# A change to a kernel

A Trainium2 kernel in raw Bass. Each change is traced through the code before it is run; then its result is given, and at the end why.

## The inputs

From the reference program:

~~~python
D_MODEL = 1024
BATCH = 1
SEQ = 512
DEPTH = 1
CTX_LEN = 256
GRID_W = 64
EPS = 1e-6
DN_HEADS = 8
DN_DK = 128
DN_DV = 128
DN_QK = DN_HEADS * DN_DK
DN_V = DN_HEADS * DN_DV
DN_CONV = 3
DN_CHUNK = 64
ATTN_HEADS = 8
ATTN_KV_HEADS = 2
ATTN_GROUP = ATTN_HEADS // ATTN_KV_HEADS
ATTN_DH = 128
ATTN_Q = ATTN_HEADS * ATTN_DH
ATTN_KV = ATTN_KV_HEADS * ATTN_DH
Q_BLOCK = 128
ROPE_THETA = 10000.0
ROPE_FREQS = ATTN_DH // 4
FFN_HIDDEN = 2816
FFN_RES_WEIGHT = 0.5
N_MOD = 9
IN_SIZES = (2 * DN_QK + DN_V, DN_V, 4 * DN_HEADS, ATTN_Q, 2 * ATTN_KV, 2 * D_MODEL)
IN_W = 2 * DN_QK + DN_V + DN_V + 4 * DN_HEADS + ATTN_Q + 2 * ATTN_KV + 2 * D_MODEL
kernel_name = 'hybrid_deltanet_gqa_macaron_prefix_block'
_drawn_inputs = setup_inputs
def setup_inputs(seed: int = 0) -> dict:
    key = jax.random.key(seed)
    ks = jax.random.split(key, 28)
    f32 = jnp.float32
    def nrm(i, shape, std):
        return std * jax.random.normal(ks[i], shape, f32)
    def gain(i, shape):
        return 1.0 + 0.1 * jax.random.normal(ks[i], shape, f32)
    dt = jnp.exp(jax.random.uniform(ks[15], (DEPTH, 2, DN_HEADS), f32, math.log(1e-3), math.log(1e-1)))
    return {
        'x': nrm(0, (BATCH, SEQ, D_MODEL), 1.0),
        'c': nrm(1, (BATCH, D_MODEL), 1.0),
        'ctx': nrm(2, (BATCH, CTX_LEN, D_MODEL), 1.0),
        'c_ctx': nrm(3, (D_MODEL,), 1.0),
        'w_mod': nrm(4, (DEPTH, D_MODEL, N_MOD * D_MODEL), 0.5 * D_MODEL ** -0.5),
        'b_mod': nrm(5, (DEPTH, N_MOD * D_MODEL), 0.01),
        'ffn1_pre': gain(6, (DEPTH, D_MODEL)),
        'ffn1_post': gain(7, (DEPTH, D_MODEL)),
        'ffn1_w_gu': nrm(8, (DEPTH, D_MODEL, 2 * FFN_HIDDEN), D_MODEL ** -0.5),
        'ffn1_w_down': nrm(9, (DEPTH, FFN_HIDDEN, D_MODEL), FFN_HIDDEN ** -0.5),
        'mix_pre': gain(10, (DEPTH, D_MODEL)),
        'mix_post': gain(11, (DEPTH, D_MODEL)),
        'w_in': nrm(12, (DEPTH, D_MODEL, IN_W), D_MODEL ** -0.5),
        'dn_conv': nrm(13, (DEPTH, DN_CONV, 2 * DN_QK + DN_V), DN_CONV ** -0.5),
        'dn_a_log': jnp.log(jax.random.uniform(ks[14], (DEPTH, 2, DN_HEADS), f32, 1.0, 16.0)),
        'dn_dt_bias': dt + jnp.log(-jnp.expm1(-dt)),
        'dn_out_norm': gain(16, (DEPTH, DN_DV)),
        'w_dn_out': nrm(17, (DEPTH, DN_V, D_MODEL), DN_V ** -0.5),
        'attn_q_norm': gain(18, (DEPTH, ATTN_DH)),
        'attn_k_norm': gain(19, (DEPTH, ATTN_DH)),
        'w_attn_out': nrm(20, (DEPTH, ATTN_Q, D_MODEL), ATTN_Q ** -0.5),
        'w_out': nrm(21, (DEPTH, D_MODEL, D_MODEL), D_MODEL ** -0.5),
        'ffn2_pre': gain(22, (DEPTH, D_MODEL)),
        'ffn2_post': gain(23, (DEPTH, D_MODEL)),
        'ffn2_w_gu': nrm(24, (DEPTH, D_MODEL, 2 * FFN_HIDDEN), D_MODEL ** -0.5),
        'ffn2_w_down': nrm(25, (DEPTH, FFN_HIDDEN, D_MODEL), FFN_HIDDEN ** -0.5),
    }
def setup_inputs(seed=0):
    import zlib
    import numpy as np
    out = dict(_drawn_inputs(seed))
    spreads = {}
    factors = {'b_mod': 3.823,
     'ffn1_post': 3.426,
     'attn_q_norm': 8.0,
     'attn_k_norm': 8.0,
     'ffn2_pre': 2.87,
     'ffn2_post': 3.91,
     'dn_out_norm': 3.493}
    for name, (base, spread) in spreads.items():
        noise = np.random.default_rng([zlib.crc32(name.encode()), seed]).standard_normal(out[name].shape)
        drawn = base * np.exp(spread * noise) if base else spread * noise
        out[name] = jnp.asarray(drawn.astype(out[name].dtype))
    for name, factor in factors.items():
        out[name] = (out[name] * factor).astype(out[name].dtype)
    return out
~~~

## The kernel

This version passes the check below. Parts that the changes do not touch are left out, as marked.

~~~python
import numpy as np
import concourse.bass as bass
from concourse import mybir
from concourse.alu_op_type import AluOpType as ALU
from contextlib import ExitStack
ACT = mybir.ActivationFunctionType
AX = mybir.AxisListType
F32 = mybir.dt.float32
F32R = mybir.dt.float32r
P = 128
D = 1024
KT = D // P
CTX, SEQ = 256, 512
T = CTX + SEQ
NC_CTX, NC_X = CTX // P, SEQ // P
NCH = NC_CTX + NC_X
EPS = 1e-6
H = 8
HKV = 2
DH = 128
HID = 2816 // P
FCH = [8, 8, 6]
RING = 4
N_FFN = 2 * HID + 3 * KT
B_FFN1 = 0
B_KV = B_FFN1 + N_FFN
B_Q = B_KV + 5
B_DN = B_Q + H
B_MERGE = B_DN + 4 * H
B_OUT = B_MERGE + 4 * KT
B_FFN2 = B_OUT + KT
NBLK = B_FFN2 + N_FFN
N_MOD = 72
N_MOD0 = 16
LEVELS = 7
V_PRE1, V_POST1, V_PREM, V_POSTM, V_PRE2, V_POST2 = range(0, 48, 8)
V_BMOD = 48
V_QN, V_KN, V_DN, V_ALOG, V_DT = range(V_BMOD + N_MOD, V_BMOD + N_MOD + 5)
V_C = V_DT + 1
NV = V_C + 2 * KT
G_CONV, G_BETA, G_GC, G_BEG, G_KD, G_DCY = 0, 9, 21, 33, 45, 57
NG = 69
class Blk:
    def __init__(self, base, it, j):
        at = base + j
        self.n = at + it * 4
        self.raw = at % RING
        self.pair = at % 2
        self.turn = at // 2 + it * 2
        self.load = at // RING + it
        self.base, self.it, self.j = base, it, j
    def ahead(self, d):
        return Blk(self.base, self.it, self.j + d)
def build(nc, W, WMOD, XT, VEC, CONV, CA, CB, OUT, XS, stop=None, dbg=None):
    ctx = ExitStack()
    with ctx:
        base0 = 16512
        def at(name, kb, shape, dt=F32):
            return nc.alloc_sbuf_tensor_at(name, [P] + shape, dt, offset=base0 + int(kb * 1024))
        def sem(name):
            return ctx.enter_context(nc.semaphore(name))
# ... lines 62 to 70 left out
        silc = at("silc", 84.5, [KT, 2])
# ... lines 72 to 75 left out
        ident, ones, tri_ge, tri_le, swap = (ca[:, i, :] for i in range(5))
# ... lines 77 to 79 left out
        X = at("X", 100, [KT, T])
        g_hi = at("g_hi", 124, [8, T], F32R)
        g_lo = at("g_lo", 148, [8, T], F32R)
        Y = at("Y", 172, [KT, T])
        sg = at("sg", 196, [T])
        gt = at("gt", 199, [T])
        w_mod0 = [at("w_mod0", 56, [4, KT * P])] + [at(f"w_mod{4 * i}", 132 + 16 * i, [4, KT * P]) for i in (1, 2, 3)]
        m_part = at("m_part", 203, [2, 2, P])
        n_sq = at("n_sq", 124, [2, T])
        n_acc = at("n_acc", 130, [T])
        n_rs = at("n_rs", 133, [T])
        n_t = at("n_t", 136, [2, T])
        n_t2 = at("n_t2", 142, [2, T])
        o_at = at("o_at", 100, [H, SEQ])
        a_kt = at("a_kt", 132, [HKV, T])
# ... lines 95 to 144 left out
        ps = ctx.enter_context(nc.psum_tensor("ps", [P, 8, 512], F32))
        S = {}
        def s(name):
            if name not in S:
                S[name] = sem(name)
            return S[name]
# ... lines 151 to 153 left out
        segs_all = [(0, CTX, 0), (CTX, T, 1)]
        segs_x = [(CTX, T, 1)]
        def bank(blk, seg):
            b = 2 * blk.pair + seg
            return ps[:, b, 0:(CTX, SEQ)[seg]]
        def half(x, lv, odd):
            n = 1 << lv
            return x.rearrange("p c (b e n) -> p c b e n", e=2, n=n)[:, :, :, odd, :]
        def halves(x, lv):
            return x.rearrange("p (c b n) -> p c b n", c=3, n=1 << lv)
        def loop(eng, iters, body, peel=False):
            if iters - peel > 0:
                with eng.Fori(0, iters - peel, 1) as it:
                    body(it)
            if peel:
                body(iters - 1)
        def all_read(eng, blocks):
            for p_ in range(2):
                eng.wait_ge(psum_read[p_], (blocks + 1 - p_) // 2 + 1)
        def ffn_parts(b0):
            b, hid = b0, 0
            for c, n in enumerate(FCH):
                yield "up", b, 2 * n, c, hid
                b += 2 * n
                yield "down", b, KT, c, hid
                b += KT
                hid += n
# ... lines 181 to 187 left out
        def _(sp):
            sp.dma_start(vec[:], VEC).then_inc(s("tables_loaded"), 16)
            for i in range(N_MOD0 // 4):
                sp.dma_start(w_mod0[i][:], WMOD[4 * i:4 * i + 4].rearrange("u p n -> p u n")).then_inc(s(f"mod0_loaded{i}"), 16)
                if i == 0:
                    sp.dma_start(X[:], XT.rearrange("(k p) t -> p k t", p=P)).then_inc(s("x_loaded"), 16)
            sp.dma_start(ca[:], CA).then_inc(s("ca_loaded"), 16)
            sp.dma_start(gall[:, :, 0:9], CONV).then_inc(s("conv_loaded"), 16)
            Wv = W.rearrange("b p (k n) -> b p k n", k=KT)
            for b in range(RING):
                sp.dma_start(raw[:, b], Wv[b]).then_inc(w_loaded[b], 16)
            def load(n, slot):
                sp.wait_ge(s("w_split"), n - RING + 1)
                sp.dma_start(raw[:, slot], Wv[bass.ds(n, 1)].rearrange("b p k n -> p (b k) n"))\
                  .then_inc(w_loaded[slot], 16)
            nload = {None: NBLK, "ffn1": B_KV + 2, "at": B_DN + 2, "dn": B_MERGE + 2}[stop]
            with sp.Fori(0, nload // RING - 1, 1) as it:
                for j in range(RING):
                    load(it * RING + (RING + j), j)
            for n in range(nload // RING * RING, nload):
                load(n, n % RING)
            if stop is None:
                sp.wait_ge(s("x_new"), 3 * KT)
                sp.dma_start(OUT.rearrange("(k p) t -> p k t", p=P), X[:, :, CTX:T]).then_inc(s("stored"), 16)
            else:
                name, val, src = dbg_src[stop]
                sp.wait_ge(s(name), val)
                sp.dma_start(dbg, src).then_inc(s("stored"), 16)
            sp.wait_ge(s("stored"), 16)
        @block.gpsimd
        def _(g):
# ... lines 219 to 227 left out
            with g.Fori(0, (N_MOD - N_MOD0) // 2 - 1, 1) as it:
                for u in range(2):
                    g.wait_ge(s("mod_part"), it * 2 + (u + 2))
                    g.dma_start(w_mod[:, u], Mv[bass.ds(it * 2 + (N_MOD0 + 2 + u), 1)].rearrange("b p k n -> p (b k) n"))\
                     .then_inc(wmod_loaded[u], 16)
            g.wait_ge(s("mod_part"), N_MOD - N_MOD0 + 1)
            g.dma_start(cb[:], CB).then_inc(s("cb_loaded"), 16)
            if stop == "ffn1":
# ... lines 236 to 239 left out
            def q_copies(it):
                g.wait_ge(s("o_at"), it * 4 + 1)
                for j in range(4):
                    g.wait_ge(s("at_rot"), it * 4 + (j + 3))
                    if j >= 2:
                        g.wait_ge(s("at_s"), it * 16 + 4 * (j - 1))
                    g.tensor_copy(a_q[:, j % 2, :], o_at[:, bass.ds(it * 4 + j, 1), :].rearrange("p a n -> p (a n)"))\
                     .then_inc(s("at_qc"), 1)
# ... lines 248 to 253 left out
            def bc(x):
                return x.unsqueeze(2).to_broadcast([P, x.shape[1], P])
# ... lines 256 to 258 left out
                def level(lv):
                    g.tensor_tensor(d_s[lv % 2][:, 1], d_l[:, 1], masks[:, 1, lv, :].unsqueeze(1).to_broadcast([P, NCH, P]),
                                    ALU.mult).then_inc(s("lvl1"), 1)
# ... lines 262 to 299 left out
        def _(a):
            zero, one, eps, eps_q = (small[:, i:i + 1] for i in range(4))
            def split(b):
                a.wait_ge(w_loaded[b.raw], (b.load + 1) * 16)
                a.activation(w_hi[:, b.pair], raw[:, b.raw], ACT.Copy).then_inc(s("w_hi"), 1)
            def step(b):
                a.wait_ge(s("gemm_done"), b.n + 1)
                if not (isinstance(b.n, int) and b.n + 2 >= NBLK):
                    split(b.ahead(2))
            def read_out(b, dst, seg_list, func=ACT.Copy):
                for lo, hi, sg_ in seg_list:
                    last = a.activation(dst(lo, hi), bank(b, sg_), func)
                last.then_inc(psum_read[b.pair], 1)
            def sumsq(r, src, lo):
                for k in range(KT):
                    if r or k >= 2:
                        a.wait_ge(s("sq_used"), KT * r + k - 1)
                    a.activation(n_sq[:, k % 2, lo:T], src(k), ACT.Square).then_inc(s("sq_ready"), 1)
                a.wait_ge(s("ss_ready"), r + 1)
                segs = segs_all if lo == 0 else segs_x
                for l, h_, sg_ in segs:
                    last = a.activation(n_rs[:, l:h_], ps[:, 4 + sg_, 0:h_ - l], ACT.Ln, bias=eps, scale=1.0 / D)
                last.then_inc(s("ln_ready"), 1)
                a.wait_ge(s("ln_ready"), r + 1)
                a.activation(n_rs[:, lo:T], n_rs[:, lo:T], ACT.Exp, scale=-0.5).then_inc(s("rstd"), 1)
            def pre_norm(r, p, lo):
                sumsq(r, lambda k: X[:, k, lo:T], lo)
                mi = (0, 3, 6)[p]
                for k in range(KT):
                    a.wait_ge(s("nrm_ready"), KT * p + k + 1)
                    if k >= 2:
                        a.wait_ge(s("h_ready"), KT * p + k - 1)
                    for l, h_, sg_ in (segs_all if lo == 0 else segs_x):
                        last = a.activation(n_t2[:, k % 2, l:h_], n_t[:, k % 2, l:h_], ACT.Identity,
                                            bias=mod[:, 8 * mi + k, sg_:sg_ + 1], scale=drv[:, 2 * p, k, sg_:sg_ + 1])
                    last.then_inc(s("h_full"), 1)
                    a.wait_ge(s("h_full"), KT * p + k + 1)
                    a.activation(h_hi[:, k, lo:T], n_t2[:, k % 2, lo:T], ACT.Copy).then_inc(s("h_rounded"), 1)
            def ffn(i, b0, seg_list, peel_last):
                lo = seg_list[0][0]
                for kind, b, n, c, hid in ffn_parts(b0):
                    lastpart = peel_last and kind == "down" and c == 2
                    def up(it):
                        for j in range(4):
                            blk = Blk(b, it, j)
                            step(blk)
                            if j % 2 == 0:
                                read_out(blk, lambda l, h_: sg[:, l:h_], seg_list, ACT.Silu)
                            else:
                                a.wait_ge(psum_read[blk.pair], blk.turn + 2)
                                p_ = it * 2 + j // 2
                                a.activation(g_hi[:, bass.ds(p_, 1), lo:T].rearrange("p a n -> p (a n)"), gt[:, lo:T],
                                             ACT.Copy).then_inc(s("g_rounded"), 1)
                    def down(it):
                        for j in range(4):
                            blk = Blk(b, it, j)
                            step(blk)
                            if c == 0:
                                read_out(blk, lambda l, h_: Y[:, bass.ds(it * 4 + j, 1), l:h_].rearrange("p a n -> p (a n)"),
                                         seg_list)
                    loop(a, n // 4, up if kind == "up" else down, lastpart)
            a.wait_ge(s("small_set"), 1)
            a.wait_ge(s("tables_loaded"), 16)
            a.activation(silc[:], vec[:, V_C:V_C + 2 * KT].rearrange("p (k c) -> p k c", c=2), ACT.Silu).then_inc(s("silc"), 1)
            split(Blk(0, 0, 0))
            split(Blk(0, 0, 1))
            a.wait_ge(s("x_loaded"), 16)
            pre_norm(0, 0, 0)
            ffn(0, B_FFN1, segs_all, False)
            all_read(a, B_FFN1 + N_FFN)
            sumsq(1, lambda k: Y[:, k, :], 0)
            a.wait_ge(s("x_new"), KT)
            if stop == "ffn1":
                return
            pre_norm(2, 1, 0)
            def item_norm(n, width):
                a.activation(a_sq[:, 0:width], a_raw[:, 0:width], ACT.Square).then_inc(s("at_sq"), 1)
                a.wait_ge(s("at_ss"), n + 1)
                if width == T:
                    a.activation(a_rs[:, 0:CTX], ps[:, 4, 0:CTX], ACT.Ln, bias=eps, scale=1.0 / DH)
                    a.activation(a_rs[:, CTX:T], ps[:, 5, 0:SEQ], ACT.Ln, bias=eps, scale=1.0 / DH).then_inc(s("at_ln"), 1)
                else:
                    a.activation(a_rs[:, 0:SEQ], ps[:, 4, 0:SEQ], ACT.Ln, bias=eps, scale=1.0 / DH).then_inc(s("at_ln"), 1)
                a.wait_ge(s("at_ln"), n + 1)
                a.activation(a_rs[:, 0:width], a_rs[:, 0:width], ACT.Exp, scale=-0.5).then_inc(s("at_rs"), 1)
# ... lines 385 to 421 left out
            def q_rstd(n, sl):
                a.wait_ge(s("at_ss"), n + 3)
                a.activation(q_rs[sl], ps[:, 4 + sl, 0:SEQ], ACT.Ln, bias=eps, scale=1.0 / DH).then_inc(s("at_ln"), 1)
                a.wait_ge(s("at_ln"), n + 3)
                a.activation(q_rs[sl], q_rs[sl], ACT.Exp, scale=-0.5).then_inc(s("at_rs"), 1)
            def queries(it):
                for j in range(4):
                    n = it * 4 + j
                    blk = Blk(B_Q, it, j)
                    step(blk)
                    a.wait_ge(s("at_nrm"), n + 1)
                    a.activation(q_raw[j % 2], bank(blk, 1), ACT.Copy).then_inc(psum_read[blk.pair], 1)
                    a.wait_ge(psum_read[blk.pair], blk.turn + 2)
                    a.activation(q_sq[j % 2], q_raw[j % 2], ACT.Square).then_inc(s("at_sq"), 1)
                    if j:
                        q_rstd(it * 4 + (j - 1), (j - 1) % 2)
                q_rstd(it * 4 + 3, 1)
# ... lines 439 to 445 left out
                def evac_pt(i):
                    a.wait_ge(s("at_tr"), it * 16 + (i + 1))
                    t = i % 4
                    a.activation(a_pt[i // 4 % 2][:, :, P * t:P * t + P].rearrange("p (b c) n -> p b c n", b=2),
                                 ps[:, 0:2, 0:384].rearrange("p b (c n) -> p b c n", c=3), ACT.Copy)\
                     .then_inc(s("at_pt"), 1)
                def out_head(j):
                    n = it * 4 + j
                    a.wait_ge(s("at_pv"), n + 1)
                    a.activation(o_at[:, bass.ds(n, 1), :].rearrange("p a n -> p (a n)"), ps[:, 2 + j % 2, 0:SEQ], ACT.Copy)\
                     .then_inc(s("o_at"), 1)
# ... lines 457 to 472 left out
            def take(b):
                a.wait_ge(s("gemm_done"), b.n + 1)
                if b.j:
                    a.wait_ge(s("conv"), b.it * 3 + b.j)
                    a.activation(d_up[:, 1:CTX + 1], bank(b, 0), ACT.Copy)
                a.activation(d_up[:, CTX + 3:T + 3], bank(b, 1), ACT.Copy).then_inc(psum_read[b.pair], 1)
                split(b.ahead(2))
# ... lines 480 to 543 left out
            for src, dst in ((o_dn, odn_hi), (o_at, oat_hi)):
                a.activation(dst[:], src[:], ACT.Copy).then_inc(s("o_rounded"), 1)
            def merge(it):
                for j in range(4):
                    blk = Blk(B_MERGE, it, j)
                    step(blk)
                    dst = (m_a[:], m_s[:, 0, :], m_b[:], m_s[:, 1, :])[j]
                    if j < 2:
                        a.wait_ge(s("merged"), it + 1)
                    if j == 2:
                        a.wait_ge(s("gated"), it * 2 + 1)
                    read_out(blk, lambda l, h_: dst, segs_x, ACT.Sigmoid if j % 2 else ACT.Copy)
                a.wait_ge(s("merged"), it + 2)
                a.activation(m_hi[:, bass.ds(it, 1), :].rearrange("p a n -> p (a n)"), m_b[:], ACT.Copy).then_inc(s("m_rounded"), 1)
            loop(a, KT, merge)
            def out_proj(it):
                for j in range(4):
                    blk = Blk(B_OUT, it, j)
                    step(blk)
                    read_out(blk, lambda l, h_: Y[:, bass.ds(it * 4 + j, 1), l:h_].rearrange("p a n -> p (a n)"), segs_x)
            a.wait_ge(s("gemm_done"), B_OUT)
            loop(a, KT // 4, out_proj)
            all_read(a, B_OUT + KT)
            sumsq(3, lambda k: Y[:, k, CTX:T], CTX)
            a.wait_ge(s("x_new"), 2 * KT)
            pre_norm(4, 2, CTX)
            ffn(1, B_FFN2, segs_x, True)
            all_read(a, NBLK)
            sumsq(5, lambda k: Y[:, k, CTX:T], CTX)
        @block.vector
        def _(v):
            def split(b):
                v.wait_ge(s("w_hi"), b.n + 1)
                v.tensor_tensor(w_lo[:, b.pair], raw[:, b.raw], w_hi[:, b.pair].bitcast(F32), ALU.subtract)\
                 .then_inc(s("w_split"), 1)
            def step(b):
                if not (isinstance(b.n, int) and b.n + 2 >= NBLK):
                    split(b.ahead(2))
            def mod_part(done, load, slot):
                v.wait_ge(wmod_loaded[slot], (load + 1) * 16)
                v.wait_ge(s("mod_fold"), done + 1)
                for k in range(KT):
                    for c in range(2):
# ... lines 587 to 592 left out
                        if k < KT - 1:
                            x.then_inc(s("mod_acc"), 1)
                x.then_inc(s("mod_part"), 1)
            def mod_sums(u0, u1, bank_):
                bias = vec[:, V_BMOD + u0:V_BMOD + u1].unsqueeze(2).to_broadcast([P, u1 - u0, 2])
                v.tensor_tensor(mod[:, u0:u1, :], ps[:, bank_, 2 * u0:2 * u1].rearrange("p (u c) -> p u c", c=2), bias, ALU.add)\
                 .then_inc(s("mod_out"), 1)
            def derive(i, mi, vcol, add, mul):
                gain = vec[:, vcol:vcol + KT].unsqueeze(2).to_broadcast([P, KT, 2])
                return v.scalar_tensor_tensor(drv[:, i], mod[:, 8 * mi:8 * mi + 8, :], add if add else mul, gain,
                                              ALU.add if add else ALU.mult, ALU.mult)
            def rstd(r, lo):
                for k in range(KT):
                    v.wait_ge(s("sq_ready"), KT * r + k + 1)
                    if k == 0:
                        if r:
                            v.wait_ge(s("sq_used"), KT * r)
                        v.tensor_copy(n_acc[:, lo:T], n_sq[:, 0, lo:T]).then_inc(s("sq_used"), 1)
                    else:
                        v.wait_ge(s("sq_used"), KT * r + k)
                        v.tensor_tensor(n_acc[:, lo:T], n_acc[:, lo:T], n_sq[:, k % 2, lo:T], ALU.add).then_inc(s("sq_used"), 1)
                v.wait_ge(s("rstd"), r + 1)
            def pre_norm(r, p, lo):
                rstd(r, lo)
                def low(k):
                    v.wait_ge(s("h_rounded"), KT * p + k + 1)
                    v.tensor_tensor(h_lo[:, k, lo:T], n_t2[:, k % 2, lo:T], h_hi[:, k, lo:T].bitcast(F32), ALU.subtract)\
                     .then_inc(s("h_ready"), 1)
                for k in range(KT):
                    if k >= 2:
                        v.wait_ge(s("h_full"), KT * p + k - 1)
                    v.tensor_tensor(n_t[:, k % 2, lo:T], X[:, k, lo:T], n_rs[:, lo:T], ALU.mult).then_inc(s("nrm_ready"), 1)
                    if k:
                        low(k - 1)
                low(KT - 1)
            def post_norm(r, p, lo):
                rstd(r, lo)
                v.wait_ge(s("h_ready"), KT * (p + 1))
                for k in range(KT):
                    if k >= 2:
                        v.wait_ge(s("x_new"), KT * p + k - 1)
                    v.tensor_tensor(n_t[:, k % 2, lo:T], Y[:, k, lo:T], n_rs[:, lo:T], ALU.mult).then_inc(s("yn"), 1)
                    v.wait_ge(s("yn"), KT * p + k + 1)
                    for l, h_, sg_ in (segs_all if lo == 0 else segs_x):
                        last = v.scalar_tensor_tensor(X[:, k, l:h_], n_t[:, k % 2, l:h_], drv[:, 2 * p + 1, k, sg_:sg_ + 1],
                                                      X[:, k, l:h_], ALU.mult, ALU.add)
                    last.then_inc(s("x_new"), 1)
                v.wait_ge(s("x_new"), KT * (p + 1))
            def ffn(i, b0, seg_list, peel_last, mod_from=None):
                lo = seg_list[0][0]
                u0 = mod_from
                pairs = i * HID
                ys = 2 * KT * i
                for kind, b, n, c, hid in ffn_parts(b0):
                    lastpart = peel_last and kind == "down" and c == 2
                    def up(it, b=b, hid=hid, u0=u0):
                        for j in range(4):
                            blk = Blk(b, it, j)
                            if j % 2 == 0:
                                step(blk)
                            else:
                                v.wait_ge(s("gemm_done"), blk.n + 1)
                                v.wait_ge(psum_read[1 - blk.pair], blk.ahead(-1).turn + 2)
                                v.wait_ge(s("g_ready"), it * 2 + (pairs + hid + j // 2 + 1))
                                for l, h_, sg_ in seg_list:
                                    last = v.tensor_tensor(gt[:, l:h_], sg[:, l:h_], bank(blk, sg_), ALU.mult)
                                last.then_inc(psum_read[blk.pair], 1)
                                step(blk)
                                p_ = it * 2 + j // 2
                                v.wait_ge(s("g_rounded"), it * 2 + (pairs + hid + j // 2 + 1))
                                v.tensor_tensor(g_lo[:, bass.ds(p_, 1), lo:T].rearrange("p a n -> p (a n)"), gt[:, lo:T],
                                                g_hi[:, bass.ds(p_, 1), lo:T].rearrange("p a n -> p (a n)").bitcast(F32),
                                                ALU.subtract).then_inc(s("g_ready"), 1)
                            if u0 is not None:
                                mod_part(it * 4 + (u0 + j), it * 2 + (u0 // 2 + j // 2), j % 2)
                    def down(it, b=b, c=c, u0=u0):
                        for j in range(4):
                            blk = Blk(b, it, j)
                            step(blk)
                            if c:
                                v.wait_ge(s("gemm_done"), blk.n + 1)
                                yk = Y[:, bass.ds(it * 4 + j, 1), :].rearrange("p a n -> p (a n)")
                                for l, h_, sg_ in seg_list:
                                    last = v.tensor_tensor(yk[:, l:h_], yk[:, l:h_], bank(blk, sg_), ALU.add)
                                last.then_inc(psum_read[blk.pair], 1)
                            if u0 is not None and j % 2:
                                mod_part(it * 2 + (u0 + j // 2), it + u0 // 2, j // 2)
                    if kind == "down" and c:
                        all_read(v, b - 2 * FCH[c])
                    loop(v, n // 4, up if kind == "up" else down, lastpart)
                    if u0 is not None:
                        u0 += n if kind == "up" else n // 2
                all_read(v, b0 + N_FFN)
            zero, one, eps, eps_q = (small[:, i:i + 1] for i in range(4))
            v.memset(zero, 0.0)
            v.memset(one, 1.0)
            v.memset(eps, EPS)
            v.memset(eps_q, EPS * DH).then_inc(s("small_set"), 1)
            v.wait_ge(s("tables_loaded"), 16)
            split(Blk(0, 0, 0))
            split(Blk(0, 0, 1))
            v.memset(m_part[:, 1], 0.0).then_inc(s("mod_part"), 1)
            v.wait_ge(s("mod_mm"), N_MOD0)
            mod_sums(0, N_MOD0, 7)
            v.wait_ge(s("mod_out"), 1)
            derive(0, 1, V_PRE1, 1.0, None).then_inc(s("drv"), 1)
            v.wait_ge(s("drv"), 1)
            pre_norm(0, 0, 0)
            ffn(0, B_FFN1, segs_all, False, 0)
            v.wait_ge(s("mod_fold"), N_MOD - N_MOD0 + 2)
            mod_sums(N_MOD0, N_MOD, 6)
            v.wait_ge(s("mod_out"), 2)
            derive(1, 2, V_POST1, None, 0.5)
            derive(2, 4, V_PREM, 1.0, None)
            derive(3, 5, V_POSTM, None, 1.0)
            derive(4, 7, V_PRE2, 1.0, None)
# ... lines 709 to 714 left out
            def item(n, width, gain, dst_x, dst_c=None, bufs=(a_raw, a_rs, a_n), bk=6):
# ... lines 716 to 727 left out
                v.wait_ge(s("at_t2"), n + 1)
                v.tensor_tensor(dst_x, a_t1[:], a_t2[:], ALU.add).then_inc(s("at_rot"), 1)
            v.wait_ge(s("cb_loaded"), 16)
            for j in range(2):
# ... lines 732 to 738 left out
            v.wait_ge(s("ba_bx"), 1)
            v.tensor_scalar(ba[32:48, :], ba[32:48, :], vec[32:48, V_DT:V_DT + 1], None, ALU.add).then_inc(s("ba_abs"), 1)
            v.wait_ge(s("ba_abs"), 1)
            v.scalar_tensor_tensor(bt[32:48, 0, :], ba[32:48, :], -1.0, ba[32:48, :], ALU.mult, ALU.max).then_inc(s("ba_abs"), 1)
            v.wait_ge(s("ba_e"), 1)
            v.tensor_scalar(bt[0:16, 1, :], bt[0:16, 0, :], 1.0, None, ALU.add).then_inc(s("ba_v"), 1)
            v.wait_ge(s("ba_v"), 1)
            v.reciprocal(bx[0:16, :], bt[0:16, 1, :])
            v.wait_ge(s("ba_e"), 4)
            v.scalar_tensor_tensor(bt[32:48, 1, :], ba[32:48, :], 0.0, bt[32:48, 0, :], ALU.max, ALU.add).then_inc(s("ba_v"), 1)
            v.wait_ge(s("ba_v"), 2)
            v.tensor_scalar(bx[32:48, :], bt[32:48, 1, :], small[32:48, 8:9], -1.0, ALU.mult, ALU.mult).then_inc(s("ba_bx"), 1)
# ... lines 751 to 756 left out
            def hc_of(t, d):
                return t[:, 48 * d:48 * d + 48].rearrange("p (c h) -> p h c", c=NCH)
# ... lines 759 to 778 left out
            def queries(it):
                def query(j):
                    n = it * 4 + j
                    item(n + 2, SEQ, vec[:, V_QN:V_QN + 1], o_at[:, bass.ds(n, 1), :].rearrange("p a n -> p (a n)"),
                         bufs=(q_raw[j % 2], q_rs[j % 2], q_n[j % 2]), bk=6 + j % 2)
                for j in range(4):
                    step(Blk(B_Q, it, j))
                    if j:
                        query(j - 1)
                query(3)
            loop(v, 2, queries)
            def heads(it):
                def normalise(i):
                    t = i % 4
                    v.wait_ge(s("at_p"), it * 16 + (i + 1))
                    v.reciprocal(a_m[:, 2, t:t + 1], a_m[:, 2, t:t + 1]).then_inc(s("at_rc"), 1)
                    v.wait_ge(s("at_rc"), it * 16 + (i + 1))
                    v.tensor_scalar(a_p[:, i % 2, :], a_p[:, i % 2, :], a_m[:, 2, t:t + 1], None, ALU.mult)\
                     .then_inc(s("at_pn"), 1)
# ... lines 798 to 811 left out
            def bc(x):
                return x.unsqueeze(2).to_broadcast([P, x.shape[1], P])
            v.wait_ge(s("gall"), 1)
            v.wait_ge(s("d_up0"), 1)
            def tables(h):
                v.tensor_copy(hc[:], gall[:, bass.ds(h, 1), :].rearrange("p a n -> p (a n)")).then_inc(s("hc"), 1)
            def dn_head(h, final):
                b = [Blk(B_DN, h, j) for j in range(4)]
                def conv(j):
                    v.wait_ge(psum_read[b[j].pair], b[j].turn + 2)
                    lo = CTX + 2 if j == 0 else 0
                    n = T + 2 - lo
                    c = d_c[:, j, lo:]
                    tap = [hc[:, 3 * j + i:3 * j + i + 1] for i in range(3)]
                    v.tensor_scalar(c, d_up[:, lo:lo + n], tap[0], None, ALU.mult).then_inc(s("tap"), 1)
                    v.wait_ge(s("tap"), h * 6 + 2 * j + 1)
                    v.scalar_tensor_tensor(c, d_up[:, lo + 1:lo + 1 + n], tap[1], c, ALU.mult, ALU.add).then_inc(s("tap"), 1)
                    v.wait_ge(s("tap"), h * 6 + 2 * j + 2)
                    v.scalar_tensor_tensor(c, d_up[:, lo + 2:lo + 2 + n], tap[2], c, ALU.mult, ALU.add).then_inc(s("conv"), 1)
                    step(b[j])
                v.wait_ge(s("hc"), h + 1)
# ... lines 833 to 851 left out
                def level(lv):
                    v.tensor_tensor(d_s[lv % 2][:, 0], d_l[:, 0], masks[:, 0, lv, :].unsqueeze(1).to_broadcast([P, NCH, P]),
                                    ALU.mult).then_inc(s("lvl0"), 1)
# ... lines 855 to 899 left out
                for t in range(NCH):
# ... lines 901 to 905 left out
                    if t < NCH - 1:
                        for d in range(2):
# ... lines 908 to 911 left out
                            else:
                                v.scalar_tensor_tensor(d_st[:, d], d_st[:, d], hc[:, G_DCY + 6 * d + c:G_DCY + 6 * d + c + 1],
                                                       ps[:, 6 + d, 0:P], ALU.mult, ALU.add).then_inc(s("sc_st"), 1)
                if not final:
                    v.wait_ge(s("sc_st"), h * 10 + 10)
                    tables(h + 1)
                v.wait_ge(s("od_copy"), h + 1)
                v.tensor_tensor(d_o[:], d_o[:], ps[:, 1, :], ALU.add).then_inc(s("od_sum"), 1)
                v.wait_ge(s("od_rstd"), h + 1)
                v.scalar_tensor_tensor(d_o[:], d_o[:], vec[:, V_DN:V_DN + 1], d_rs[:, 0:SEQ], ALU.mult, ALU.mult)\
# ... lines 922 to 931 left out
            for i, (src, hi, lo) in enumerate(((o_dn, odn_hi, odn_lo), (o_at, oat_hi, oat_lo))):
                v.wait_ge(s("o_rounded"), i + 1)
                v.tensor_tensor(lo[:], src[:], hi[:].bitcast(F32), ALU.subtract).then_inc(s("o_split"), 1)
            v.wait_ge(s("o_split"), 2)
            v.sem_inc(s("merged"), 1)
            def merge(it):
# ... lines 938 to 945 left out
                v.wait_ge(s("gated"), it * 2 + 2)
                v.tensor_tensor(m_b[:], m_a[:], m_b[:], ALU.add).then_inc(s("merged"), 1)
                v.wait_ge(s("m_rounded"), it + 1)
                v.tensor_tensor(m_lo[:, bass.ds(it, 1), :].rearrange("p a n -> p (a n)"), m_b[:],
                                m_hi[:, bass.ds(it, 1), :].rearrange("p a n -> p (a n)").bitcast(F32), ALU.subtract)\
                 .then_inc(s("m_ready"), 1)
            loop(v, KT, merge)
            def out_proj(it):
                for j in range(4):
                    step(Blk(B_OUT, it, j))
            loop(v, KT // 4, out_proj)
            v.wait_ge(s("x_back"), 16)
            post_norm(3, 1, CTX)
            pre_norm(4, 2, CTX)
            ffn(1, B_FFN2, segs_x, True)
            post_norm(5, 2, CTX)
        @block.tensor
        def _(pe):
            def mm(out, lhsT, rhs, start=True, stop=True):
                return pe.matmul(out, lhsT, rhs, start=start, stop=stop)
            def gemm(b, hi, lo, seg_list, kt=KT, off=0, ready=None):
                pe.wait_ge(s("w_split"), b.n + 1)
                pe.wait_ge(psum_read[b.pair], b.turn + 1)
                for k in range(kt):
                    if ready is not None:
                        pe.wait_ge(ready[0], ready[1] + k + 1)
                    for i, (w, x) in enumerate(((w_hi, hi), (w_hi, lo), (w_lo, hi))):
                        for l, h_, sg_ in seg_list:
                            last = mm(bank(b, sg_), w[:, b.pair, k, :], x[:, k, l - off:h_ - off],
                                      k == 0 and i == 0, k == kt - 1 and i == 2)
                last.then_inc(s("gemm_done"), 1)
            def mod_fold(done, slot):
                pe.wait_ge(s("mod_part"), done + 1)
                for c in range(2):
                    col = 2 * (N_MOD0 - 1) + c
                    at_ = slice(2 * done + col, 2 * done + col + 1) if isinstance(done, int) else bass.ds(done * 2 + col, 1)
                    last = mm(ps[:, 6, at_], m_part[:, slot, c, :], ones[:, 0:1])
                last.then_inc(s("mod_fold"), 1)
            def sum_partitions(r, lo):
                pe.wait_ge(s("sq_used"), KT * (r + 1))
                for l, h_, sg_ in (segs_all if lo == 0 else segs_x):
                    last = mm(ps[:, 4 + sg_, 0:h_ - l], ones, n_acc[:, l:h_])
                last.then_inc(s("ss_ready"), 1)
            def ffn(i, b0, seg_list, mod_from=None):
                u0 = mod_from
                pairs = i * HID
                for kind, b, n, c, hid in ffn_parts(b0):
                    if kind == "up":
                        def body(it, b=b, u0=u0, c=c):
                            for j in range(4):
                                gemm(Blk(b, it, j), h_hi, h_lo, seg_list, ready=(s("h_ready"), 2 * KT * i) if j == 0 and c == 0 else None)
                                if u0 is not None:
                                    mod_fold(it * 4 + (u0 + j), 1 - j % 2)
                    else:
                        def body(it, b=b, u0=u0, c=c, hid=hid):
                            for j in range(4):
                                gemm(Blk(b, it, j), g_hi, g_lo, seg_list, FCH[c],
                                     ready=(s("g_ready"), pairs + hid + 1) if j == 0 else None)
                                if u0 is not None and j % 2:
                                    mod_fold(it * 2 + (u0 + j // 2), 1 - j // 2)
                    loop(pe, n // 4, body)
                    if u0 is not None:
                        u0 += n if kind == "up" else n // 2
            pe.wait_ge(s("silc"), 1)
            for u in range(N_MOD0):
                pe.wait_ge(s(f"mod0_loaded{u // 4}"), 16)
                for k in range(KT):
                    last = mm(ps[:, 7, 2 * u:2 * u + 2], w_mod0[u // 4][:, u % 4, P * k:P * k + P], silc[:, k, :],
                              k == 0, k == KT - 1)
                last.then_inc(s("mod_mm"), 1)
            pe.wait_ge(s("ca_loaded"), 16)
            sum_partitions(0, 0)
            ffn(0, B_FFN1, segs_all, 0)
            mod_fold(N_MOD - N_MOD0, 1)
            sum_partitions(1, 0)
            if stop == "ffn1":
                return
            sum_partitions(2, 0)
            for j in range(2):
                gemm(Blk(B_KV, 0, j), h_hi, h_lo, segs_all, ready=(s("h_ready"), KT))
                pe.wait_ge(s("at_sq"), j + 1)
                mm(ps[:, 4, 0:CTX], ones, a_sq[:, 0:CTX])
                mm(ps[:, 5, 0:SEQ], ones, a_sq[:, CTX:T]).then_inc(s("at_ss"), 1)
                if j:
                    pe.wait_ge(s("at_rot"), j)
# ... lines 1031 to 1050 left out
            mm(ps[:, 6, 48:96], tri_ge, bg[:, :, 40:48])
            mm(ps[:, 6, 96:192], ones, bg[:, :, 32:48]).then_inc(s("ba_sum"), 1)
            pe.wait_ge(s("ba_x"), 3)
            def queries(it):
                def q_sum(j):
                    n = it * 4 + j
                    pe.wait_ge(s("at_sq"), n + 3)
                    mm(ps[:, 4 + j % 2, :], ones, q_sq[j % 2]).then_inc(s("at_ss"), 1)
                def q_swap(j):
                    n = it * 4 + j
                    pe.wait_ge(s("at_nrm"), n + 3)
                    mm(ps[:, 6 + j % 2, :], swap, q_n[j % 2]).then_inc(s("at_swap"), 1)
# ... lines 1063 to 1075 left out
                def scores(i):
                    j, t = i // 4, i % 4
                    if t == 0:
                        pe.wait_ge(s("at_qc"), it * 4 + (j + 1))
                    if i >= 2:
                        pe.wait_ge(s("at_p"), it * 16 + (i - 1))
                    for k in range(2):
                        last = mm(ps[:, 4 + 2 * (i % 2) + k, 0:384], a_q[:, j % 2, P * t:P * t + P],
                                  a_kt[:, bass.ds(it, 1), 384 * k:384 * k + 384].rearrange("p a n -> p (a n)"))
                    last.then_inc(s("at_s"), 1)
# ... lines 1086 to 1111 left out
            def dn_gemm(h, j):
                gemm(Blk(B_DN, h, j), h_hi, h_lo, segs_x if j in (0, 3, 4) else segs_all)
            def dn_head(h, final):
# ... lines 1115 to 1126 left out
                mm(ps[:, 5, 0:CTX], ones, d_sq[:, SEQ:SEQ + CTX])
                mm(ps[:, 6, :], ones, d_sq[:, SEQ + CTX:]).then_inc(s("d_ss"), 1)
                dn_gemm(h, 3)
                off = [c * P + (2 if c >= NC_CTX else 0) for c in range(NCH)]
                def tokens(i):
                    for c in range(NCH):
                        last = pe.transpose(ps[:, 2 - 2 * i + c // 3, P * (c % 3):P * (c % 3) + P],
                                             d_c[:, 1 + i, off[c]:off[c] + P], ident)
                    last.then_inc(s("d_tok"), 1)
# ... lines 1136 to 1211 left out
                pe.wait_ge(s("od_sq"), h + 1)
                mm(ps[:, 2, :], ones, d_sq[:, 0:SEQ]).then_inc(s("od_ss"), 1)
            dn_gemm(0, 0)
            with pe.Fori(0, H - 1, 1) as h:
# ... lines 1216 to 1220 left out
            def merge(it):
                for j in range(4):
                    hi, lo, off = ((odn_hi, odn_lo, CTX), (h_hi, h_lo, 0), (oat_hi, oat_lo, CTX), (h_hi, h_lo, 0))[j]
                    gemm(Blk(B_MERGE, it, j), hi, lo, segs_x, off=off)
            loop(pe, KT, merge)
            pe.wait_ge(s("m_ready"), KT)
            def out_proj(it):
                for j in range(4):
                    gemm(Blk(B_OUT, it, j), m_hi, m_lo, segs_x, off=CTX)
            loop(pe, KT // 4, out_proj)
            sum_partitions(3, CTX)
            sum_partitions(4, CTX)
            ffn(1, B_FFN2, segs_x)
            sum_partitions(5, CTX)
ORDER = [list(range(NCH)), list(range(NC_CTX))[::-1] + list(range(NC_CTX, NCH))[::-1]]
def _constants():
    i = np.arange(P)
    eye = np.eye(P, dtype=np.float32)
# ... lines 1239 to 1250 left out
    pos = np.stack([np.repeat(np.arange(SEQ // 64), 64), np.tile(np.arange(64), SEQ // 64)]).astype(np.float32)
# ... lines 1252 to 1258 left out
def _tiles(w):
    K, N = w.shape
    t = w.reshape(K // P, P, N // P, P).transpose(2, 1, 0, 3)
    if K < D:
        t = np.concatenate([t, np.zeros((N // P, P, KT - K // P, P), w.dtype)], 2)
    return t.reshape(N // P, P, D)
def _ffn_blocks(w_gu, w_down):
    gu = _tiles(w_gu)
    out, hid = [], 0
    for n in FCH:
        pair = np.stack([gu[hid:hid + n], gu[HID + hid:HID + hid + n]], 1)
        out += [pair.reshape(2 * n, P, D), _tiles(w_down[hid * P:(hid + n) * P])]
        hid += n
    return out
def layout(i):
# ... lines 1274 to 1282 left out
    W = np.concatenate(_ffn_blocks(i["ffn1_w_gu"][0], i["ffn1_w_down"][0])
# ... lines 1284 to 1295 left out
    return dict(W=W, WMOD=_tiles(i["w_mod"][0]), XT=np.concatenate([i["ctx"][0], i["x"][0]]).T,
                VEC=vec, CONV=conv, CA=ca, CB=cb)
def kernel(**inputs):
    import concourse.bacc as bacc
    from concourse.bass_utils import run_bass_kernel_spmd as run
    arrays = {k: np.ascontiguousarray(a) for k, a in layout({k: np.asarray(a) for k, a in inputs.items()}).items()}
    nc = bacc.Bacc("TRN2", target_bir_lowering=False, num_devices=1)
    args = [nc.dram_tensor(k, a.shape, F32, kind="ExternalInput").ap() for k, a in arrays.items()]
    out = nc.dram_tensor("out", [D, SEQ], F32, kind="ExternalOutput").ap()
    spill = nc.dram_tensor("x_spill", [P, KT, SEQ], F32, kind="Internal").ap()
    build(nc, *args, out, spill)
    r = run(nc, [arrays], core_ids=[0])
    return np.ascontiguousarray(r.results[0]["out"].T).reshape(1, SEQ, D)
~~~

## The check

Each version is built for the chip and then run in the instruction-level simulator with its race detector on. The run must end, and the outputs must be finite and agree with the reference within bounds. A version can fail by a data race, a semaphore race, a deadlock, NaN or inf, wrong values, a read of memory that it has not written, or a refusal by the build. The simulator fills memory that was never written with NaN and refuses most reads of bytes that still belong to an earlier tile.

## Change 1, to the kernel above

~~~diff
--- before.py
+++ after.py
@@ -32,6 +32,7 @@
 NBLK = B_FFN2 + N_FFN
 N_MOD = 72
 N_MOD0 = 16
+DVE_MOD0 = [8, 9, 10, 11, 12, 13]
 LEVELS = 7
 V_PRE1, V_POST1, V_PREM, V_POSTM, V_PRE2, V_POST2 = range(0, 48, 8)
 V_BMOD = 48
@@ -85,6 +86,7 @@
         gt = at("gt", 199, [T])
         w_mod0 = [at("w_mod0", 56, [4, KT * P])] + [at(f"w_mod{4 * i}", 132 + 16 * i, [4, KT * P]) for i in (1, 2, 3)]
         m_part = at("m_part", 203, [2, 2, P])
+        m0_part = at("m0_part", 196, [len(DVE_MOD0), 2, P])
         n_sq = at("n_sq", 124, [2, T])
         n_acc = at("n_acc", 130, [T])
         n_rs = at("n_rs", 133, [T])
@@ -310,11 +312,14 @@
                 for lo, hi, sg_ in seg_list:
                     last = a.activation(dst(lo, hi), bank(b, sg_), func)
                 last.then_inc(psum_read[b.pair], 1)
-            def sumsq(r, src, lo):
+            def squares(r, src, lo, ready=None):
                 for k in range(KT):
                     if r or k >= 2:
                         a.wait_ge(s("sq_used"), KT * r + k - 1)
+                    if ready is not None:
+                        a.wait_ge(s("x_new"), ready + k + 1)
                     a.activation(n_sq[:, k % 2, lo:T], src(k), ACT.Square).then_inc(s("sq_ready"), 1)
+            def rstd(r, lo):
                 a.wait_ge(s("ss_ready"), r + 1)
                 segs = segs_all if lo == 0 else segs_x
                 for l, h_, sg_ in segs:
@@ -323,7 +328,9 @@
                 a.wait_ge(s("ln_ready"), r + 1)
                 a.activation(n_rs[:, lo:T], n_rs[:, lo:T], ACT.Exp, scale=-0.5).then_inc(s("rstd"), 1)
             def pre_norm(r, p, lo):
-                sumsq(r, lambda k: X[:, k, lo:T], lo)
+                if r:
+                    squares(r, lambda k: X[:, k, lo:T], lo, KT * (p - 1))
+                rstd(r, lo)
                 mi = (0, 3, 6)[p]
                 for k in range(KT):
                     a.wait_ge(s("nrm_ready"), KT * p + k + 1)
@@ -361,14 +368,15 @@
             a.wait_ge(s("small_set"), 1)
             a.wait_ge(s("tables_loaded"), 16)
             a.activation(silc[:], vec[:, V_C:V_C + 2 * KT].rearrange("p (k c) -> p k c", c=2), ACT.Silu).then_inc(s("silc"), 1)
+            a.wait_ge(s("x_loaded"), 16)
+            squares(0, lambda k: X[:, k, :], 0)
             split(Blk(0, 0, 0))
             split(Blk(0, 0, 1))
-            a.wait_ge(s("x_loaded"), 16)
             pre_norm(0, 0, 0)
             ffn(0, B_FFN1, segs_all, False)
             all_read(a, B_FFN1 + N_FFN)
-            sumsq(1, lambda k: Y[:, k, :], 0)
-            a.wait_ge(s("x_new"), KT)
+            squares(1, lambda k: Y[:, k, :], 0)
+            rstd(1, 0)
             if stop == "ffn1":
                 return
             pre_norm(2, 1, 0)
@@ -564,12 +572,13 @@
             a.wait_ge(s("gemm_done"), B_OUT)
             loop(a, KT // 4, out_proj)
             all_read(a, B_OUT + KT)
-            sumsq(3, lambda k: Y[:, k, CTX:T], CTX)
-            a.wait_ge(s("x_new"), 2 * KT)
+            squares(3, lambda k: Y[:, k, CTX:T], CTX)
+            rstd(3, CTX)
             pre_norm(4, 2, CTX)
             ffn(1, B_FFN2, segs_x, True)
             all_read(a, NBLK)
-            sumsq(5, lambda k: Y[:, k, CTX:T], CTX)
+            squares(5, lambda k: Y[:, k, CTX:T], CTX)
+            rstd(5, CTX)
         @block.vector
         def _(v):
             def split(b):
@@ -601,7 +610,7 @@
                 gain = vec[:, vcol:vcol + KT].unsqueeze(2).to_broadcast([P, KT, 2])
                 return v.scalar_tensor_tensor(drv[:, i], mod[:, 8 * mi:8 * mi + 8, :], add if add else mul, gain,
                                               ALU.add if add else ALU.mult, ALU.mult)
-            def rstd(r, lo):
+            def sum_squares(r, lo):
                 for k in range(KT):
                     v.wait_ge(s("sq_ready"), KT * r + k + 1)
                     if k == 0:
@@ -611,9 +620,8 @@
                     else:
                         v.wait_ge(s("sq_used"), KT * r + k)
                         v.tensor_tensor(n_acc[:, lo:T], n_acc[:, lo:T], n_sq[:, k % 2, lo:T], ALU.add).then_inc(s("sq_used"), 1)
+            def pre_norm(r, p, lo):
                 v.wait_ge(s("rstd"), r + 1)
-            def pre_norm(r, p, lo):
-                rstd(r, lo)
                 def low(k):
                     v.wait_ge(s("h_rounded"), KT * p + k + 1)
                     v.tensor_tensor(h_lo[:, k, lo:T], n_t2[:, k % 2, lo:T], h_hi[:, k, lo:T].bitcast(F32), ALU.subtract)\
@@ -626,7 +634,7 @@
                         low(k - 1)
                 low(KT - 1)
             def post_norm(r, p, lo):
-                rstd(r, lo)
+                v.wait_ge(s("rstd"), r + 1)
                 v.wait_ge(s("h_ready"), KT * (p + 1))
                 for k in range(KT):
                     if k >= 2:
@@ -688,17 +696,33 @@
             v.memset(one, 1.0)
             v.memset(eps, EPS)
             v.memset(eps_q, EPS * DH).then_inc(s("small_set"), 1)
+            v.memset(m_part[:, 1], 0.0).then_inc(s("mod_part"), 1)
+            sum_squares(0, 0)
+            v.wait_ge(s("silc"), 1)
+            for i, u in enumerate(DVE_MOD0):
+                v.wait_ge(s(f"mod0_loaded{u // 4}"), 16)
+                for k in range(KT):
+                    for c in range(2):
+                        acc, w = m0_part[:, i, c, :], w_mod0[u // 4][:, u % 4, P * k:P * k + P]
+                        if k == 0:
+                            x = v.tensor_scalar(acc, w, silc[:, k, c:c + 1], None, ALU.mult)
+                        else:
+                            v.wait_ge(s("mod0_acc"), 14 * i + 2 * k + c - 1)
+                            x = v.scalar_tensor_tensor(acc, w, silc[:, k, c:c + 1], acc, ALU.mult, ALU.add)
+                        if k < KT - 1:
+                            x.then_inc(s("mod0_acc"), 1)
+                x.then_inc(s("mod0_part"), 1)
             v.wait_ge(s("tables_loaded"), 16)
-            split(Blk(0, 0, 0))
-            split(Blk(0, 0, 1))
-            v.memset(m_part[:, 1], 0.0).then_inc(s("mod_part"), 1)
             v.wait_ge(s("mod_mm"), N_MOD0)
             mod_sums(0, N_MOD0, 7)
             v.wait_ge(s("mod_out"), 1)
             derive(0, 1, V_PRE1, 1.0, None).then_inc(s("drv"), 1)
+            split(Blk(0, 0, 0))
+            split(Blk(0, 0, 1))
             v.wait_ge(s("drv"), 1)
             pre_norm(0, 0, 0)
             ffn(0, B_FFN1, segs_all, False, 0)
+            sum_squares(1, 0)
             v.wait_ge(s("mod_fold"), N_MOD - N_MOD0 + 2)
             mod_sums(N_MOD0, N_MOD, 6)
             v.wait_ge(s("mod_out"), 2)
@@ -955,9 +979,11 @@
                     step(Blk(B_OUT, it, j))
             loop(v, KT // 4, out_proj)
             v.wait_ge(s("x_back"), 16)
+            sum_squares(3, CTX)
             post_norm(3, 1, CTX)
             pre_norm(4, 2, CTX)
             ffn(1, B_FFN2, segs_x, True)
+            sum_squares(5, CTX)
             post_norm(5, 2, CTX)
         @block.tensor
         def _(pe):
@@ -981,6 +1007,13 @@
                     at_ = slice(2 * done + col, 2 * done + col + 1) if isinstance(done, int) else bass.ds(done * 2 + col, 1)
                     last = mm(ps[:, 6, at_], m_part[:, slot, c, :], ones[:, 0:1])
                 last.then_inc(s("mod_fold"), 1)
+            def sum_squares(r, lo):
+                for k in range(KT):
+                    pe.wait_ge(s("sq_ready"), KT * r + k + 1)
+                    for l, h_, sg_ in (segs_all if lo == 0 else segs_x):
+                        last = mm(ps[:, 4 + sg_, 0:h_ - l], ones, n_sq[:, k % 2, l:h_], k == 0, k == KT - 1)
+                    last.then_inc(s("sq_used"), 1)
+                pe.sem_inc(s("ss_ready"), 1)
             def sum_partitions(r, lo):
                 pe.wait_ge(s("sq_used"), KT * (r + 1))
                 for l, h_, sg_ in (segs_all if lo == 0 else segs_x):
@@ -1008,6 +1041,8 @@
                         u0 += n if kind == "up" else n // 2
             pe.wait_ge(s("silc"), 1)
             for u in range(N_MOD0):
+                if u in DVE_MOD0:
+                    continue
                 pe.wait_ge(s(f"mod0_loaded{u // 4}"), 16)
                 for k in range(KT):
                     last = mm(ps[:, 7, 2 * u:2 * u + 2], w_mod0[u // 4][:, u % 4, P * k:P * k + P], silc[:, k, :],
@@ -1015,12 +1050,17 @@
                 last.then_inc(s("mod_mm"), 1)
             pe.wait_ge(s("ca_loaded"), 16)
             sum_partitions(0, 0)
+            for i, u in enumerate(DVE_MOD0):
+                pe.wait_ge(s("mod0_part"), i + 1)
+                for c in range(2):
+                    last = mm(ps[:, 7, 2 * u + c:2 * u + c + 1], m0_part[:, i, c, :], ones[:, 0:1])
+                last.then_inc(s("mod_mm"), 1)
             ffn(0, B_FFN1, segs_all, 0)
             mod_fold(N_MOD - N_MOD0, 1)
             sum_partitions(1, 0)
             if stop == "ffn1":
                 return
-            sum_partitions(2, 0)
+            sum_squares(2, 0)
             for j in range(2):
                 gemm(Blk(B_KV, 0, j), h_hi, h_lo, segs_all, ready=(s("h_ready"), KT))
                 pe.wait_ge(s("at_sq"), j + 1)
@@ -1229,7 +1269,7 @@
                     gemm(Blk(B_OUT, it, j), m_hi, m_lo, segs_x, off=CTX)
             loop(pe, KT // 4, out_proj)
             sum_partitions(3, CTX)
-            sum_partitions(4, CTX)
+            sum_squares(4, CTX)
             ffn(1, B_FFN2, segs_x)
             sum_partitions(5, CTX)
 ORDER = [list(range(NCH)), list(range(NC_CTX))[::-1] + list(range(NC_CTX, NCH))[::-1]]
~~~

### Trace

**Step 1. The hunks in order.**
- `DVE_MOD0`: six modulation units, 8 to 13, are named.
- `m0_part` is placed at 196 KB, shape `[6, 2, 128]` F32.
- ScalarE: `sumsq` becomes `squares` (`n_sq`, `sq_ready`, `sq_used`, optional `x_new`) and `rstd` (banks 4 and 5, `n_rs`).
- ScalarE `pre_norm`: for r = 2 and 4, squares run per tile of `X`. For r = 0 they move ahead of the splits.
- ScalarE call sites for r = 1, 3, 5: `squares`, then `rstd`. Two whole-tensor `x_new` waits go.
- VectorE: `rstd` becomes `sum_squares`. `pre_norm` and `post_norm` keep only the `rstd` wait. `sum_squares` is called for r = 0, 1, 3, 5.
- VectorE start: the memset moves, six units are computed into `m0_part` (`mod0_acc`, `mod0_part`), and the splits go after `derive`.
- TensorE: a new `sum_squares` (banks 4 and 5, `sq_used`, `ss_ready`) serves r = 2 and 4. Units 8 to 13 are skipped and later folded into bank 7.

**Step 2. Does `m0_part` overlap anything live?** Its size is 6·2·128·4 = 6144 bytes, so it covers 196 to 202 KB. That is `sg` (196–199) and `gt` (199–202). `w_mod12` ends at 196 and `m_part` starts at 203. ScalarE first writes `sg` after `gemm_done` of block 0, and TensorE issues that gemm after the folds that read `m0_part`. Matmuls complete in program order. `gt` is written after a `gemm_done` wait too. No fault is found among the printed allocations.

**Step 3. Do the `mod0_acc` counts fit?** Each unit increments 14 times, for k = 0..6 and two c. For i = 0, k = 1, c = 0 the wait is 1, which `(0,0)` supplies. For i = 0, k = 7, c = 1 the wait is 14, and all 14 are there. For i = 1, k = 1, c = 0 the wait is 15, supplied by unit 1's first write. For i = 5, k = 7, c = 1 it is 84, the total. At k = 7 only c = 1 increments `mod0_part`, and the c = 0 write precedes it on VectorE, whose queue is strict FIFO according to the Trainium skill's PSUM page. Scalar `silc[:, k, c:c+1]` is a legal `[P, 1]` operand, and `silc` is awaited. The weights are awaited through `mod0_loaded2` and `mod0_loaded3`.

**Step 4. Does the start deadlock?** SP queues vec, the weights, X, CA and RING blocks with no waits between. ScalarE does `silc`, then `squares(0)`. At k = 2 it needs `sq_used` 1, and VectorE runs `sum_squares(0, 0)` before the modulation work. At k = 7 it needs 6. TensorE runs ten units (`mod_mm` = 10), then `sum_partitions(0, 0)` at `sq_used` 8, then six folds (`mod_mm` = 16). VectorE reaches `mod_mm` 16 after `mod0_part` 6. ScalarE's splits follow the squares, and VectorE's splits wait for `w_hi` 1 and 2. No cycle.

**Step 5. Is bank 7 right after the folds?** Each fold is a one-column matmul with start and stop both true. It clears bits over the bank, not data, so finished columns of other units keep their values. No accumulation group is open there. `mod_sums(0, N_MOD0, 7)` waits for 16, so read and write do not meet.

**Step 6. Who reuses the weight buffers?** Units 8 to 13 lie at 164–196 KB, later `g_lo` and `Y`. VectorE writes `g_lo` after its wait for `mod_mm` 16, which follows its reads through `mod0_part`. ScalarE writes `Y` after a `gemm_done` that follows `mod0_part`. Ordered.

**Step 7. Can `sq_used` be met by the wrong engine's increments?** VectorE gives 1–16 for r = 0, 1. TensorE waits for 16 in `sum_partitions(1, 0)` before giving 17–24. VectorE's r = 3 start waits `KT * r` = 24. TensorE waits 32 in `sum_partitions(3, CTX)` before r = 4, and VectorE waits 40 for r = 5. The handovers are ordered.

**Step 8. Are the new `X` reads ordered?** For r = 2, p = 1, `ready` = 0, and tile k waits `x_new >= k + 1`, incremented after the last segment of tile k. Tile 7 waits for 8. For r = 4, p = 2, `ready` = 8, so tile 0 waits 9 and tile 7 waits 16. ScalarE's later overwrite of `n_rs` is therefore behind VectorE's last `post_norm` read.

**Step 9. Is `n_sq` reused safely for r = 2?** Tile k waits `sq_used >= 16 + k - 1`. At k = 2 that is 17, the completion of TensorE's tile 0; at k = 7 it is 22, tile 5. The slot is free. The matmul group has start only at k = 0, with each segment in its own bank, so accumulation is right.

**Step 10. Does `ss_ready` prove that banks 4 and 5 are complete?** The lines are `last.then_inc(s("sq_used"), 1)` in the loop, and afterwards `pe.sem_inc(s("ss_ready"), 1)`. The increment is no longer attached to a matmul. The PSUM page of the Trainium skill says that semaphore operations are sequencer instructions, that the sequencer waits only for earlier instructions to be dispatched, and that a trailing increment may fire while the matmul is in flight.

No wait on `sq_used` stands between the last matmul and this `sem_inc`. TensorE's last wait is `sq_ready >= 24`, which releases the k = 7 matmuls but says nothing of their end.

**Step 11. Does another wait on ScalarE cover it?** After `squares(2, ...)` the highest `sq_used` awaited is 22, which proves tile 5 only. Then `rstd(2, 0)` waits `ss_ready >= 3` and reads `ps[:, 4 + sg_, 0:h_ - l]` by `ACT.Ln`. The matmuls of tiles 6 and 7 write those same banks and have no completion edge to that read. VectorE is no help, since it waits for `rstd`, which comes later.

The existing `v.sem_inc(s("merged"), 1)` differs: `v.wait_ge(s("o_split"), 2)` precedes it, so its producers have completed. Here no such line is present. This is an unordered TensorE write against a ScalarE read in one bank, first at r = 2 and again at r = 4.

**Step 12. The remaining places.** `sum_squares(1, 0)` runs after VectorE's last `mod_part`, so TensorE's final `mod_fold` is supplied. `n_acc` is rewritten only after `rstd` of the earlier round. For r = 3 and 5 `sum_partitions` keeps its attached increment. Lines 709–714 are left out; they presumably hold the r = 1 and r = 2 norm calls.

**Step 13. Weighing.** The start-up rework, buffers and counts hold. The fault is the detached `ss_ready` in TensorE's `sum_squares`: ScalarE's Ln read of banks 4 and 5 is not ordered behind the last matmuls. Wrong values could follow from it, but the unordered access is met first. The forecast is a data race at r = 2; the remaining doubt is whether the simulator lets that increment overtake the matmuls.

Verdict before the run: it fails with a data race (chance of passing: 17 in 100).

### Result

The version failed with a data race.

~~~text
PsumBankConflict: PSUM bank conflict (core 0): Activation READ(ps) and the earlier PE WRITE(ps) both use PSUM bank 4, partitions 0-31, and nothing orders them: the earlier instruction is PE instruction #3393 and engine Activation is only synchronized with PE instructions through #3390.
Prior Instruction I-7416 :  PE Matmult wait:S[sq_ready]>=24 out=[dt.float32@ps_set+2048:[[4096, 128], [1, 256]]] in=[dt.float32@n_sq_75_set+768:[[1536, 128], [1, 256]], dt.float32@ca_54_set+128:[[640, 128], [1, 128]]] start_tensor_calc=False stop_tensor_calc=True tile_size=(128, 128) tile_position=(0, 0) 
Current Instruction I-869 : ACT Activation wait:S[ss_ready]>=3 out=[dt.float32@n_rs_77_set:[[768, 128], [1, 256]]] in=[dt.float32@ps_set+2048:[[4096, 128], [1, 256]], dt.float32@small_59_set+2:[[32, 128], [1, 1]], 0.0009765625, 0] func=ActivationFunctionType.Ln 
~~~

## Trying a fix

Step 10 found it, and step 11 the missing edge. The read is Ln after `ss_ready` >= 3. The write is PE #3393, tile 7's bank 4 matmul after `sq_ready` >= 24; #3390 fits tile 5, proved by `sq_used` 22. `pe.sem_inc` needs tile 7's completion first, also at r = 4.

~~~diff
--- before.py
+++ after.py
@@ -1014,4 +1014,5 @@
                         last = mm(ps[:, 4 + sg_, 0:h_ - l], ones, n_sq[:, k % 2, l:h_], k == 0, k == KT - 1)
                     last.then_inc(s("sq_used"), 1)
+                pe.wait_ge(s("sq_used"), KT * (r + 1))
                 pe.sem_inc(s("ss_ready"), 1)
             def sum_partitions(r, lo):
~~~

TensorE now waits for `sq_used` 24 at r = 2 and 40 at r = 4, counts that its own attached increments supply, so `ss_ready` follows the last matmul of both banks. No cycle arises, since those matmuls need nothing later. VectorE's next increments, 25 and 41, are ordered after the counted ones or do not exist. What remains is a second fault in rounds 3 to 5, which the first run never reached; the recounted handovers make that unlikely. Chance of passing: 90 in 100.

The patched version passed the check.

The check found no further fault, in rounds 3 to 5 or elsewhere; the patched version was not run on a chip. It cures the fault by putting `ss_ready` behind TensorE's completed matmuls. The added wait orders no later matmul that was free before: the next gemm's matmuls wait for `h_ready`, which needs this sum anyway. The forecast's "or do not exist" is false: VectorE gives both 25 and 41, each after its own wait for 24 or 40.

## Why change 1 failed

The deciding rule is on the Trainium skill's PSUM page: a sequencer-only increment behind a matmul can fire while that matmul is in flight, so it signals no completion. Without a wait for that matmul or an explicit drain before it on the same engine, the checker grants it no order either. Before the change these rounds used `sum_partitions`, whose `ss_ready` sat on the last matmul. A chip is exposed too: by the same page, overlapping access to one bank and quadrant raises `PSUM_COLLISION` and can return wrong data (not run).

The trace in hindsight. Steps 10 and 11 decided it: the detached increment, and `sq_used` 22 proving "tile 5 only".

Step 6 is false in "Units 8 to 13 lie at 164–196 KB": six units of 4 KB occupy 164–188 KB. The two buffers reach 196, so its ordering argument is unaffected.

Step 12 guessed that left-out lines "presumably hold" the r = 1 and r = 2 norm calls.

The result settles step 13's doubt about the increment overtaking the matmuls: the checker takes it as no order. The repeat at r = 4 was not reached in the failing version; the patched version waits for `sq_used` 40 there.

To carry over. When a change moves a semaphore increment off the last matmul onto a separate `sem_inc`, check that the same engine first waits for that matmul's completion, or that the increment sits on a drain. If neither holds, count which matmul the consumer's other waits actually prove finished.
